# A change to a kernel

A Trainium2 kernel in raw Bass. Each change is traced through the code before it is run; then its result is given, and at the end why.

## The inputs

From the reference program:

~~~python
D_MODEL = 1024
BATCH = 1
SEQ = 256
DEPTH = 1
HEAD_DIM = 64
DILATED_GROUPS = ((128, 1), (512, 4), (2048, 16))
N_DIL = len(DILATED_GROUPS)
HEADS_PER_GROUP = 8
N_ATTN_HEADS = N_DIL * HEADS_PER_GROUP
ATTN_WIDTH = N_ATTN_HEADS * HEAD_DIM
ATTN_OUT_WIDTH = HEADS_PER_GROUP * HEAD_DIM
ATTN_BLOCK = 128
N_REL_BUCKETS = 32
REL_MAX_DISTANCE = 2048
D_INNER = 2 * D_MODEL
SSM_HEAD_DIM = 64
N_SSM_HEADS = D_INNER // SSM_HEAD_DIM
N_SSM_GROUPS = 4
HEADS_PER_SSM_GROUP = N_SSM_HEADS // N_SSM_GROUPS
D_STATE = 128
CONV_WIDTH = 4
SSD_CHUNK = 128
XBC_WIDTH = D_INNER + 2 * N_SSM_GROUPS * D_STATE
N_BRANCHES = 2
D_FF = -(-8 * D_MODEL // (3 * 256)) * 256
IN_PROJ_WIDTH = 3 * ATTN_WIDTH + D_INNER + XBC_WIDTH + N_SSM_HEADS + N_BRANCHES * D_MODEL
EPS = 1e-6
DEPTH_2 = 4
GRID_W = 64
CTX_LEN = 256
N_MIXERS = 3
D_FF_2 = 4 * D_MODEL
GLA_HEADS = 4
GLA_KEY_DIM = D_MODEL // 2
GLA_VAL_DIM = D_MODEL
GLA_DK = GLA_KEY_DIM // GLA_HEADS
GLA_DV = GLA_VAL_DIM // GLA_HEADS
def setup_inputs(seed=0):
    out = dict(first_inputs(seed))
    for name, value in second_inputs(seed + 1).items():
        if name != "x":
            out[name + "_2"] = value
    return out
def setup_inputs(seed=0):
    import zlib
    import numpy as np
    out = dict(_drawn_inputs(seed))
    spreads = {}
    factors = {'norm1_w': 2.782,
     'conv_b': 3.427,
     'ssm_norm_w': 4.72,
     'norm2_w': 3.795,
     'g_norm_mix_2': 5.091,
     'g_norm_mlp_2': 3.401,
     'gla_b_g_2': 4.261,
     'gla_g_head_2': 8.0,
     'conv_b_pw1_2': 43.289,
     'conv_b_dw_2': 37.326,
     'conv_ln_g_2': 43.538,
     'conv_ln_b_2': 178.795,
     'conv_b_pw2_2': 64.0,
     'attn_g_q_2': 28.379,
     'attn_g_k_2': 25.991,
     'd_skip': 2.9}
    for name, (base, spread) in spreads.items():
        noise = np.random.default_rng([zlib.crc32(name.encode()), seed]).standard_normal(out[name].shape)
        drawn = base * np.exp(spread * noise) if base else spread * noise
        out[name] = __import__('jax').numpy.asarray(drawn.astype(out[name].dtype))
    for name, factor in factors.items():
        out[name] = (out[name] * factor).astype(out[name].dtype)
    return out
~~~

## The kernel

This version passes the check below. Parts that the changes do not touch are left out, as marked.

~~~python
from contextlib import ExitStack
import numpy as np
import concourse.bass as bass
from concourse import mybir
F32 = mybir.dt.float32
F32R = mybir.dt.float32r
ALU = mybir.AluOpType
ACT = mybir.ActivationFunctionType
AX = mybir.AxisListType
P = 128
D = 1024
KC = D // P
S = 256
T2 = 2 * S
# ... lines 15 to 17 left out
RAW = 4
# ... lines 19 to 21 left out
HD = 64
GROUP_HEADS = 8
# ... lines 24 to 39 left out
GH = 4
DV = 256
GCH = 64
# ... lines 43 to 45 left out
QH = 16
MODC = 6 * KC
def layout(items):
    at, n = {}, 0
    for name, w in items:
        at[name] = (n, w)
        n += w
    return at, n
VEC, NVEC = layout([
# ... lines 55 to 59 left out
CST, NCST = layout([("ident", P), ("ones", P), ("tri", P), ("blocks", P), ("causal", GCH), ("anticausal", GCH),
                    ("restart", T2), ("strips", 2)])
def constants():
# ... lines 63 to 95 left out
    rope = np.zeros((P, P + 2 * S), np.float32)
# ... lines 97 to 106 left out
class Role:
    def __init__(self, eng, sems):
        self.eng, self.sems, self.n = eng, sems, {}
    def value(self, key):
        return self.n.get(key, 0)
    def next(self, name, k=1, key=None):
        key = key or "w " + name
        self.n[key] = self.n.get(key, 0) + k
        return self.sems[name], self.value(key)
    def made(self, name, k=1):
        self.n["m " + name] = self.n.get("m " + name, 0) + k
        return self.sems[name], k
    def answered(self, made, taken):
        return self.sems[taken], self.value("m " + made)
    def own(self, name):
        return self.sems[name], self.value("m " + name)
SEMS = (["raw_loaded%d" % i for i in range(RAW)] + [
    "params_loaded", "x_loaded", "rel_table", "rel_stored", "rel_loaded0", "rel_loaded1", "wg2_loaded",
    "rope_loaded", "result_ready", "stored",
    "cond_ready", "mod_ready", "mod_taken", "mod_rows", "mod_rows_taken", "hi_ready", "lo_ready", "chunk_ready", "chunk_taken", "part_ready", "part_hi", "part_lo",
    "dve_step", "act_step", "norm_input", "square_ready", "square_summed", "sum_ready", "stat_read", "rstd_ready",
    "gate_ready", "rel_rows", "cin_ready", "conv_ready",
    "scores_ready", "logits_taken", "neg_max", "exp_ready", "recip_ready", "probs_ready", "turned_ready",
    "turned_taken", "values_ready",
    "dt_abs", "dt_log", "dta_ready", "sums_ready", "xs_turned", "xs_taken", "b_turned", "b_taken",
    "toend_in", "toend_exp", "toend_ready", "state_ready", "state_taken", "cb_ready", "cb_taken",
    "spread_ready", "gap_ready", "decay_ready", "spread_exp", "mix_ready", "y_ready", "y_taken",
# ... lines 134 to 140 stand in the diff
        u.extend((what, k) for k in range(n))
    run("q", 6)
    run("k", 6)
    run("v", 6)
    run("attn_branch", 4)
    run("xbc", 12)
    run("dt", 1)
    run("z", 8)
    run("ssm", 8)
    run("gates", 8)
    run("out", 4)
    for p, n in enumerate((8, 8, 6)):
        run(("ffn_in", p), n)
        run(("ffn_out", p), 4)
    for i in range(LAYERS):
        if i % 3 == 0:
            run(("gla_g1", i // 3), 1)
            run(("gla_qk", i // 3), 4)
            run(("gla_v", i // 3), 4)
            run(("gla_r", i // 3), 4)
            run(("gla_out", i // 3), 4)
        elif i % 3 == 1:
# ... lines 163 to 170 stand in the diff
            run((("mlp_out", i), p), 4)
    ring = []
    for n, block in enumerate(u):
# ... lines 174 to 188 left out
    if what in ("q", "k", "v"):
# ... lines 190 to 200 left out
def places(ring):
    split = [p for p, (what, k) in enumerate(ring) if not is_mod(what)]
    plain = [p for p, (what, k) in enumerate(ring) if is_mod(what)]
    at = {}
    for n, p in enumerate(split):
        what, k = ring[p]
# ... lines 207 to 211 left out
def place(nc, ctx):
    b = Buffers()
    def sb(stack, name, shape, dt=F32):
        return stack.enter_context(nc.sbuf_tensor(name, shape, dt))
    b.vec = sb(ctx, "vec", [P, NVEC])
    b.cst = sb(ctx, "cst", [P, NCST])
# ... lines 218 to 221 left out
    b.part = [sb(ctx, f"part{i}", [P, T2]) for i in range(4)]
# ... lines 223 to 227 left out
    b.sg = [sb(ctx, f"sg{i}", [P, T2]) for i in range(2)]
    b.small = sb(ctx, "small", [P, 64])
# ... lines 230 to 258 left out
    b.xn = [sb(ctx, f"xn{n}", [P, KC, T2], F32R) for n in ("hi", "lo")]
    with ExitStack() as st:
        b.hid = [sb(st, f"hid{n}", [P, KC, T2], F32R) for n in ("hi", "lo")]
    with ExitStack() as st:
# ... lines 263 to 269 left out
        b.ends, b.att = two("ends", [P, 8]), two("att", [P, 4, GCH])
        b.qb0 = [sb(st, f"qb{i}", [P, T2]) for i in range(2)]
        b.kdt0 = [sb(st, f"kdt{i}", [P, 4, P]) for i in range(2)]
        b.gs2 = [[b.sg[i][:, j * DV:(j + 1) * DV] for j in range(2)] for i in range(2)]
# ... lines 274 to 277 left out
        b.tap = [sb(st, f"tap{i}", [P, T2]) for i in range(4)]
        b.taps = sb(st, "taps", [P, T2])
    with ExitStack() as st:
# ... lines 281 to 288 stand in the diff
    return b.gqk[:, h, :] if d else b.qb0[h % 2][:]
def turned_keys(b, h, d):
    return b.gqk[:, GH + h, :].rearrange("p (a t) -> p a t", t=P) if d else b.kdt0[h % 2][:]
def decay_buffers(b, h, d):
# ... lines 293 to 298 stand in the diff
    sp.dma_start(b.x[:], dram["x"]).then_inc(R.sems["x_loaded"], 16)
    sp.dma_start(b.rel[:], dram["rel"]).then_inc(R.sems["params_loaded"], 16)
    sp.dma_start(b.relb[:], dram["relb"]).then_inc(R.sems["params_loaded"], 16)
    wall, ring = dram["wall"], dram["ring"]
    split, plain, at = places(ring)
    for pos in range(len(ring)):
        if pos >= RAW:
            before = pos - RAW
            if is_mod(ring[before][0]):
                sp.wait_ge(R.sems["mod_rows"], plain.index(before) + 1)
            else:
                sp.wait_ge(R.sems["lo_ready"], split.index(before) + 1)
# ... lines 311 to 315 left out
def products(nc, b, R, pe, ring):
    mm = nc.tensor.matmul
    g = {"chunks": 0, "unit": 0, "norms": 0, "mods": 0}
    split, plain, at = places(ring)
    bank = b.bank
    cst = lambda name: b.cst[:, CST[name][0]:CST[name][0] + CST[name][1]]
    ident, ones, tri = cst("ident"), cst("ones"), cst("tri")
    def three(out, w, x, first, last):
        (wh, wl), (xh, xl) = w, x
        mm(out, wh, xh, start=first, stop=False)
        mm(out, wh, xl, start=False, stop=False)
        return mm(out, wl, xh, start=False, stop=last)
    def unit(x, t, kc=KC, k0=0, tokens_out=False, fresh=False, single=False):
        s = g["unit"] % SPL
        pe.wait_ge(*R.next("lo_ready"))
        for c in range(1 if single else 2):
# ... lines 332 to 335 left out
            if not tokens_out:
                for k in range(kc):
                    if fresh and c == 0:
                        pe.wait_ge(*R.next("part_lo"))
                    last = three(out[:, 0:t], [w[s][:, k, c * P:(c + 1) * P] for w in (b.whi, b.wlo)],
                                 [h[:, k0 + k, 0:t] for h in x], k == 0, k == kc - 1)
            else:
                tiles = t // P // 2
# ... lines 344 to 356 left out
            pe.wait_ge(R.sems["chunk_taken"], g["chunks"] - 1)
# ... lines 358 to 389 left out
    def stage(n, x, t, fresh=False, beside=None, **kw):
        for k in range(n):
            what, number = ring[split[g["unit"]]]
            unit(x, t, fresh=fresh and k == 0, **kw)
            if beside:
                beside(k)
            mod = mod_beside(what, number)
            if mod:
                mods(mod[0], 1, bank[5], 2 * GAPM if mod[0] else 0)
                if mod[1] == MODU - 1:
                    mod_sums(MODU * (mod[0] + 1) - 1, mod[0], bank[5], 0)
# ... lines 401 to 408 left out
        last = mm(bank[5 + gr][0:GROUP_HEADS, 0:384], b.relb[:, gr * GROUP_HEADS:(gr + 1) * GROUP_HEADS],
                  b.rel[:, 0:384], start=True, stop=True)
    last.then_inc(*R.made("rel_rows"))
    norm_sum(S)
    stage(6, b.xn1, S, fresh=True)
    stage(6, b.xn1, S)
    stage(6, b.xn1, S, tokens_out=True)
    pe.wait_ge(R.sems["chunk_taken"], 2 * at["attn_branch"])
    steps = [(h, qt) for h in range(GROUP_HEADS) for qt in range(2)]
    def scores(n):
        h, qt = steps[n]
        nk = P * (qt + 1)
        base = HD * (h % 2)
        if n >= 2:
            pe.wait_ge(*R.next("logits_taken"))
        for gr in range(NG):
            c = gr * 4 + h // 2
            out = bank[4][:, gr * P:(gr + 1) * P] if qt == 0 else \
                bank[6 + gr // 2][:, (gr % 2) * S:(gr % 2) * S + nk]
            last = mm(out, b.qk[base:base + HD, c, qt * P:(qt + 1) * P],
                      b.qk[base:base + HD, 12 + c, 0:nk], start=True, stop=True)
        last.then_inc(*R.made("scores_ready"))
    before = R.n["w part_lo"]
    def values(n):
        h, qt = steps[n]
        kt = qt + 1
        if n >= 8 and n % 4 == 0:
            pe.wait_ge(R.sems["part_lo"], before + h // 2 - 1)
        base = HD * (h % 2)
        for i in range(NG * kt):
            col = (i // kt) * GROUP_HEADS * HD + h * HD
            last = mm(bank[2 + (h // 2) % 2][base:base + HD, qt * P:(qt + 1) * P],
                      b.v[:, i % kt, col:col + HD], b.turned[n % 2][:, i, :], start=(i == 0),
                      stop=(i == NG * kt - 1))
        last.then_inc(*R.made("values_ready"))
    scores(0)
    for n, (h, qt) in enumerate(steps):
        if n + 1 < len(steps):
            scores(n + 1)
        kt = qt + 1
# ... lines 449 to 459 left out
    stage(4, b.ao, S, kc=4, fresh=True)
    stage(12, b.xn1, S)
    stage(1, b.xn1, S, tokens_out=True)
# ... lines 463 to 465 left out
                pe.wait_ge(R.sems["chunk_taken"], 2 * at["z"])
# ... lines 467 to 475 left out
        last = mm(bank[6][:, ct * 64 + 32:ct * 64 + 64], ones, b.dt[:, 2, ct, :], start=True, stop=True)
    last.then_inc(*R.made("sums_ready"))
    for gr in range(SSM_G):
        last = nc.tensor.transpose(bank[7][:, gr * P:(gr + 1) * P], b.xbc[:, 16 + gr, 0:P], ident)
# ... lines 480 to 526 left out
        norm_sum(S, n=4)
    stage(4, b.big, S, fresh=True)
    stage(4, b.big, S, k0=KC, fresh=True)
    stage(8, b.xn1, S)
    stage(4, b.big, S, fresh=True)
    norm_sum(S)
    for p, n in enumerate((8, 8, 6)):
        stage(n, b.xn1, S, fresh=(p == 0))
        stage(4, b.big, S, kc=n, fresh=True)
    norm_sum(S)
    def gla(i, t):
# ... lines 538 to 560 left out
        def turn(h, c, tiles, out):
            for tt in tiles:
                last = nc.tensor.transpose(out[:, tt * P:(tt + 1) * P], b.go[:, tt, c * P:(c + 1) * P], ident)
            last.then_inc(*R.made("ot_ready"))
# ... lines 565 to 571 left out
        stage(1, b.xn, T2, fresh=True, single=True)
        pe.wait_ge(R.sems["chunk_taken"], 2 * at[("gla_qk", i // 3)])
        stage(4, b.xn, T2, beside=first_gates)
        stage(4, b.xn, T2, tokens_out=True, beside=first_weights)
        for _ in slow_unit(b.xn, t):
            pass
        pe.wait_ge(R.sems["chunk_taken"], 2 * at[("gla_r", i // 3)])
        CHUNK = ((4, 5, 6, 7, 0, 1, 2, 3), (7, 6, 5, 4, 3, 2, 1, 0))
        for h in range(GH):
            ahead = h + 1 < GH
            beside = slow_unit(b.xn, t) if ahead else iter(())
# ... lines 583 to 629 left out
            for _ in beside:
# ... lines 631 to 633 left out
        for c in range(2):
            turn(GH - 1, c, range(2), (turn_bank, gate_bank)[c])
        pe.wait_ge(*R.next("ot_taken", 2))
        pe.wait_ge(R.sems["chunk_taken"], 2 * at[("gla_out", i // 3)])
        stage(4, b.xn, t, fresh=True)
    def conv():
        stage(8, b.xn, T2, fresh=True)
        pe.wait_ge(*R.next("mean_summed", KC - 1))
        mm(bank[5][:, :], ones, b.nmean[:], start=True, stop=True).then_inc(*R.made("mean_ready"))
# ... lines 643 to 700 stand in the diff
            norm_sum(t)
            return
        mods(i + 1, 2, bank[5], m)
# ... lines 704 to 719 left out
def splits_and_functions(nc, b, R, act, ring):
    fn = nc.scalar.activation
    g = {"unit": 0, "taken": 0, "part": 0}
    blocks, plain, at = places(ring)
    bank = b.bank
# ... lines 725 to 734 left out
    def part(dst, src=None, width=None, by_chunk=None):
        if by_chunk is None:
            act.wait_ge(*R.next("part_ready"))
        else:
            act.wait_ge(R.sems["chunk_taken"], by_chunk)
        src = b.part[g["part"] % 4][:, 0:width] if src is None else src
        nc.scalar.copy(dst, src).then_inc(*R.made("part_hi"))
        g["part"] += 1
    def chunk():
        act.wait_ge(*R.next("chunk_ready", 1, "evac"))
    def room():
        act.wait_ge(R.sems["chunk_taken"], R.value("evac") + (-2))
    def stage(n, body=None, last=False):
        for k in range(n):
            if not (last and k == n - 1):
                split()
            if body is None:
                R.n["evac"] = R.n.get("evac", 0) + 2
            else:
                body(k)
            g["taken"] += 1
    def bank_of(c):
        return bank[2 * (g["taken"] % SPL) + c]
    def square(c, src, t):
        if c == 2 or c >= 4:
            act.wait_ge(*R.next("square_summed"))
        fn(b.part[c % 2][:, 0:t], src, ACT.Square).then_inc(*R.made("square_ready"))
    def squares(src, t, n=KC):
        act.wait_ge(*R.next("norm_input"))
        act.wait_ge(R.sems["part_lo"], R.value("m part_hi"))
# ... lines 765 to 770 left out
                act.wait_ge(R.sems["chunk_taken"], R.value("evac"))
# ... lines 772 to 785 left out
    act.wait_ge(R.sems["dve_step"], 1)
# ... lines 787 to 794 left out
    def exponent(n):
        act.wait_ge(*R.next("neg_max"))
        nk = P * (n % 2 + 1)
        fn(b.logits[n % 2][:, :, 0:nk], b.logits[n % 2][:, :, 0:nk], ACT.Exp, bias=b.small[:, 20 + n % 2:21 + n % 2],
           accum_out=b.small[:, 24 + n % 2:25 + n % 2]).then_inc(*R.made("exp_ready"))
    for n in range(2 * GROUP_HEADS):
        exponent(n)
        act.wait_ge(*R.next("recip_ready"))
        nk = P * (n % 2 + 1)
        fn(b.logits[n % 2][:, :, 0:nk], b.logits[n % 2][:, :, 0:nk], ACT.Copy,
           scale=b.small[:, 28 + n % 2:29 + n % 2]).then_inc(*R.made("probs_ready"))
# ... lines 806 to 822 left out
    fn(ab, ab, ACT.Exp, scale=-1.0).then_inc(*R.made("act_step"))
    act.wait_ge(*R.own("act_step"))
    fn(ab, ab, ACT.Ln, bias=1.0).then_inc(*R.made("dt_log"))
# ... lines 826 to 874 left out
    def gla(i, t):
# ... lines 876 to 895 left out
        def output_norm(h, half):
            act.wait_ge(*R.next("o_ready"))
            at = 4 * h + 2 * half
            for tt in range(2):
                fn(b.modrow[:], bank[6 + half][:, tt * DV:(tt + 1) * DV], ACT.Square,
                   accum_out=b.small[:, at + tt:at + tt + 1]).then_inc(*R.made("act_step"))
# ... lines 902 to 910 left out
        def gated_parts(c, n, waits):
            for fc in range(c, c + n):
                act.wait_ge(*R.next("ot_taken", waits if fc == c else 1))
                nc.scalar.copy(b.xn[0][:, fc, 0:t], b.silu[:, fc, 0:t]).then_inc(*R.made("part_hi"))
# ... lines 915 to 958 left out
    def conv():
        def glu(k):
# ... lines 961 to 964 left out
            fn(b.sg[0][:], bank_of(1)[:], ACT.Sigmoid, bias=b.vec[:, bg:bg + 1]).then_inc(*R.made("gate_ready"))
            act.wait_ge(R.sems["chunk_taken"], R.value("evac") - 1)
            for j in range(TAPS_BESIDE):
# ... lines 968 to 971 left out
                fn(b.tap[(k * TAPS_BESIDE + j) % 4][:].rearrange("p (s t) -> p s t", s=2),
                   b.u[:, k, :, tap:tap + S], ACT.Copy, scale=b.vec[:, w:w + 1]).then_inc(*R.made("tap_product"))
        stage(8, glu)
        act.wait_ge(*R.next("mean_ready"))
        fn(b.nmean[:], bank[5][:], ACT.Copy, scale=1.0 / D).then_inc(*R.made("mean_taken"))
        squares(lambda c: b.dw[:, c, :], T2)
        rstd(T2, D)
        for c in range(KC):
            act.wait_ge(*R.next("ln_ready"))
            fn(b.sg[c % 2][:], b.dw[:, c, :], ACT.Sigmoid).then_inc(*R.made("gate_ready"))
# ... lines 982 to 1017 stand in the diff
        if i == 0:
            norm(T2)
        else:
            rstd(T2, D)
# ... lines 1022 to 1028 left out
        rstd(t, D)
        operand_parts(t)
        def hidden(k):
            for c in range(2):
                chunk()
                room()
                fn(b.sg[c][:, 0:t], bank_of(c)[:, 0:t], ACT.Relu).then_inc(*R.made("gate_ready"))
# ... lines 1036 to 1041 left out
def halves_and_mixes(nc, b, R, pool, ring, dram):
    tt = nc.gpsimd.tensor_tensor
    g = {"part": 0}
    split, plain, at = places(ring)
    def part(hi, lo, src=None, width=None):
        pool.wait_ge(*R.next("part_hi"))
        src = b.part[g["part"] % 4][:, 0:width] if src is None else src
        tt(lo, src, hi, ALU.subtract).then_inc(*R.made("part_lo"))
        g["part"] += 1
    def sum_squares(t, n=KC):
        total = b.part[2][:, 0:t]
        for c in range(1, n):
            pool.wait_ge(*R.next("square_ready", 2 if c == 1 else 1))
            if c > 1:
                pool.wait_ge(*R.own("square_summed"))
# ... lines 1057 to 1067 left out
    for h in range(GROUP_HEADS):
# ... lines 1069 to 1071 left out
        pool.dma_start(b.bias[h % 2][:], window).then_inc(R.sems[f"rel_loaded{h % 2}"], 16)
# ... lines 1073 to 1079 left out
        last = tt(b.gap[n % 2][:], b.gap[n % 2][:], b.cbm[:, gr:gr + 1, :].to_broadcast([P, 4, P]), ALU.mult)
# ... lines 1081 to 1096 left out
    for i in range(LAYERS):
# ... lines 1098 to 1100 left out
        if i % 3 == 0:
            pool.wait_ge(R.sems["chunk_taken"], 2 * at[("gla_g1", i // 3)])
# ... lines 1103 to 1105 left out
        elif i % 3 == 1:
            for k in range(KC):
                for j in range(1, TAPS_BESIDE):
                    n = k * TAPS_BESIDE + j
                    pool.wait_ge(*R.next("tap_product", 2 if j == 1 else 1))
                    if j > 1:
                        pool.wait_ge(*R.own("tap_summed"))
                    elif k:
                        pool.wait_ge(*R.own("dw_ready"))
                    tt(b.taps[:], b.tap[n % 4][:], b.tap[(n - 1) % 4][:] if j == 1 else b.taps[:], ALU.add) \
                        .then_inc(*R.made("tap_summed"))
                pool.wait_ge(*R.next("dw_partial"))
                pool.wait_ge(*R.own("tap_summed"))
                tt(b.dw[:, k, :], b.dw[:, k, :], b.taps[:], ALU.add).then_inc(*R.made("dw_ready"))
                if k:
                    pool.wait_ge(*R.own("dw_ready"))
                    if k > 1:
                        pool.wait_ge(*R.own("mean_summed"))
                    tt(b.nmean[:], b.dw[:, k, :], b.dw[:, 0, :] if k == 1 else b.nmean[:], ALU.add) \
                        .then_inc(*R.made("mean_summed"))
# ... lines 1126 to 1132 stand in the diff
        parts(KC, b.xn, t)
        for p in range(4):
            parts(KC, b.hid, t)
def vectors(nc, b, R, dve, ring):
    ttn, sct, stt, cp = nc.vector.tensor_tensor, nc.vector.tensor_scalar, nc.vector.scalar_tensor_tensor, \
        nc.vector.tensor_copy
    g = {"unit": 0, "taken": 0, "part": 0, "rows": 0}
    blocks, plain, at = places(ring)
    bank = b.bank
    def vec(name, c=0, w=1):
        o = VEC[name][0]
        if isinstance(c, int):
            return b.vec[:, o + c:o + c + w]
        return b.vec[:, bass.ds(c + o, w)]
    def cst(name):
        return b.cst[:, CST[name][0]:CST[name][0] + CST[name][1]]
# ... lines 1149 to 1152 left out
    def step(ins):
        ins.then_inc(*R.made("dve_step"))
        dve.wait_ge(*R.own("dve_step"))
    def split():
        u = g["unit"]
        dve.wait_ge(*R.next("hi_ready"))
        ttn(b.wlo[u % SPL][:], b.raw[blocks[u] % RAW][:], b.whi[u % SPL][:], ALU.subtract).then_inc(*R.made("lo_ready"))
        g["unit"] += 1
    def part(width):
        if g["part"] >= 4:
            dve.wait_ge(*R.next("part_lo"))
        g["part"] += 1
        return b.part[(g["part"] - 1) % 4][:, 0:width]
# ... lines 1166 to 1168 left out
    def chunk():
        dve.wait_ge(*R.next("chunk_ready"))
    def bank_of(c):
        return bank[2 * (g["taken"] % SPL) + c]
    def stage(n, body, last=False):
        for k in range(n):
            if not (last and k == n - 1):
                split()
            what, number = ring[blocks[g["taken"]]]
            body(k)
            g["taken"] += 1
            beside = mod_beside(what, number)
            if beside:
                take_rows(bank[5])
                if beside[1] == MODU - 1:
                    m = 2 * GAPM if beside[0] else 0
                    take_mods(beside[0], m, MODU - m, bank[5])
    def take_rows(bank_of_rows):
# ... lines 1187 to 1190 left out
        cp(b.modrow[:], bank_of_rows[:, 0:UC]).then_inc(*R.made("mod_rows_taken"))
        g["rows"] += 1
    def take_mods(layer, k, n, sums):
# ... lines 1194 to 1198 left out
        if k + n == MODU:
            dve.wait_ge(*R.own("mod_taken"))
# ... lines 1201 to 1206 left out
    def take_to(buf, t, off=0, reverse=False, scale=None):
        def body(k):
            for c in range(2):
                chunk()
                dst, src = at_chunk(buf, k * 2 + (off + c)), bank_of(c)[:, 0:t]
                if reverse:
                    dst = dst.rearrange("p (a t) -> p a t", t=P)
                    src = src.rearrange("p (a t) -> p a t", t=P)[:, :, ::-1]
                if scale is None:
                    cp(dst, src).then_inc(*R.made("chunk_taken"))
                else:
                    sct(dst, src, scale, None, ALU.mult).then_inc(*R.made("chunk_taken"))
        return body
    def x_ready():
        cp(b.small[:, 62:63], b.small[:, 63:64]).then_inc(*R.made("norm_input"))
# ... lines 1222 to 1243 left out
        last = ttn(b.reltab[:, gr, :], bank[5 + gr][0:GROUP_HEADS, 0:384],
                   b.rel[0:GROUP_HEADS, 384 * (gr + 1):384 * (gr + 2)], ALU.add)
# ... lines 1246 to 1248 left out
    stage(6, take_to(b.qk, S, reverse=True))
    stage(6, take_to(b.qk, S, off=12))
# ... lines 1251 to 1256 left out
    def front(n):
        h, qt = n // 2, n % 2
        nk = P * (qt + 1)
        L = b.logits[n % 2]
        dve.wait_ge(*R.next("scores_ready"))
        if qt == 0:
            dve.wait_ge(*R.next(f"rel_loaded{h % 2}", 16))
        o = P - P * qt
        if qt == 0:
            stt(L[:, :, 0:nk], bank[4][:, 0:NG * P].rearrange("p (g k) -> p g k", g=NG), HD ** -0.5,
                b.bias[h % 2][:, :, o:o + nk], ALU.mult, ALU.add).then_inc(*R.made("logits_taken"))
        else:
            stt(L[:, 0:2, :], bank[6][:].rearrange("p (g k) -> p g k", g=2), HD ** -0.5,
                b.bias[h % 2][:, 0:2, o:o + nk], ALU.mult, ALU.add).then_inc(*R.made("dve_step"))
            stt(L[:, 2, :], bank[7][:, 0:nk], HD ** -0.5, b.bias[h % 2][:, 2, o:o + nk],
                ALU.mult, ALU.add).then_inc(*R.made("logits_taken"))
            dve.wait_ge(*R.own("dve_step"))
        dve.wait_ge(*R.own("logits_taken"))
        step(nc.vector.tensor_reduce(b.small[:, 16 + n % 2:17 + n % 2], L[:, :, 0:nk], AX.XY, ALU.max))
        sct(b.small[:, 20 + n % 2:21 + n % 2], b.small[:, 16 + n % 2:17 + n % 2], -1.0, None, ALU.mult) \
            .then_inc(*R.made("neg_max"))
    def pair(c):
        dve.wait_ge(*R.next("values_ready", 4))
        cp(part(S).rearrange("p (a t) -> p a t", t=P),
           bank[2 + c % 2][:, 0:S].rearrange("p (a t) -> p a t", t=P)[:, :, ::-1]).then_inc(*R.made("part_ready"))
    front(0)
    for n in range(16):
        kt = n % 2 + 1
# ... lines 1285 to 1292 left out
        last = cp(turned[:, 0:n0, :], bank[0][:, 0:n0 * P].rearrange("p (a t) -> p a t", t=P))
# ... lines 1294 to 1302 left out
    def conv4(k):
        for c in range(2):
            dve.wait_ge(*R.next("cin_ready"))
            R.n["w chunk_ready"] += 1
            ch = k * 2 + c
# ... lines 1308 to 1335 left out
        last = stt(b.dt[:, 2, ct, :], b.dt[:, 3, ct, :], -1.0, b.dt[:, 7, 0, :], ALU.mult, ALU.mult)
# ... lines 1337 to 1346 left out
        last = cp(b.dt[:, 4 + s, :, :], bank[6][:, 0:128].rearrange("p (c s h) -> p s c h", c=2, s=2)[:, s, :, :])
# ... lines 1348 to 1374 left out
    for n in range(16):
# ... lines 1376 to 1379 left out
        for c in range(2):
            ch = quad * 2 + c
# ... lines 1382 to 1396 left out
    for gr in range(SSM_G):
        x_ready()
        dve.wait_ge(*R.next("rstd_ready"))
        for c in range(4):
            ch = 4 * gr + c
# ... lines 1402 to 1413 left out
    def take_gates(k):
        for c in range(2):
            R.n["w chunk_ready"] += 1
            dve.wait_ge(*R.next("gate_ready"))
            ch = 2 * (k % 4) + c
# ... lines 1419 to 1468 left out
    def add_gated(i, v, t):
        def body(k):
            for c in range(2):
                chunk()
                for s, o in streams(t):
                    ch = 2 * k + c
# ... lines 1475 to 1478 left out
    def gla(i, t):
# ... lines 1480 to 1526 left out
        def scale_output(h, half):
            dve.wait_ge(*R.next("osq_ready"))
            for tt in (2 * half, 2 * half + 1):
                col = 32 + 4 * h + tt
# ... lines 1531 to 1546 left out
        def qk(k):
            for c in range(2):
                chunk()
                ch = 2 * k + c
                scale = (D // 2 // GH) ** -0.5 if k < 2 else 1.0
# ... lines 1552 to 1556 left out
        def vtake(k):
            for c in range(2):
                chunk()
                cp(b.gv[:, 2 * c:2 * c + 2, k * UC:(k + 1) * UC], bank_of(c)[:].rearrange("p (a n) -> p a n", a=2)) \
                    .then_inc(*R.made("chunk_taken"))
            if k == 0:
                dve.wait_ge(*R.own("chunk_taken"))
                decay(0, 0)
                decay(0, 1)
            elif k < 3:
                take_weights(0, k - 1)
# ... lines 1568 to 1622 left out
    def conv(i):
        for c in range(KC):
            for o in (0, PADT + S):
                nc.vector.memset(b.u[:, c, :, o:o + PADT], 0.0).then_inc(*R.made("dve_step"))
        dve.wait_ge(*R.own("dve_step"))
        def glu(k):
# ... lines 1629 to 1631 left out
            stt(u, bank_of(0)[:].rearrange("p (s t) -> p s t", s=2), vec("pw1_b", k),
                b.sg[0][:].rearrange("p (s t) -> p s t", s=2), ALU.add, ALU.mult).then_inc(*R.made("chunk_taken"))
            chunk()
            dve.wait_ge(*R.own("chunk_taken"))
            acc = b.dw[:, k, :].rearrange("p (s t) -> p s t", s=2)
            w = lambda tap: vec("dw_w", k * TAPS + tap)
            sct(acc, b.u[:, k, :, 0:S], w(0), vec("dw_b", k), ALU.mult, ALU.add).then_inc(*R.made("chunk_taken"))
            dve.wait_ge(*R.own("chunk_taken"))
# ... lines 1640 to 1647 left out
        for c in range(KC):
            ttn(b.dw[:, c, :], b.dw[:, c, :], b.nmean[:], ALU.subtract).then_inc(*R.made("dve_step"))
        x_ready()
        dve.wait_ge(*R.next("rstd_ready"))
# ... lines 1652 to 1658 left out
        def take(k):
            for c in range(2):
                chunk()
                ch = 2 * k + c
                step(sct(b.sg[c][:], bank_of(c)[:], vec("pw2_b", ch), None, ALU.add))
                for s, o in streams(T2):
                    last = stt(b.x[:, ch, o:o + S], b.sg[c][:, o:o + S], mcol(i, 2, ch, s),
                               b.x[:, ch, o:o + S], ALU.mult, ALU.add)
                last.then_inc(*R.made("chunk_taken"))
        stage(4, take)
    def silu(c):
# ... lines 1670 to 1722 stand in the diff
        t = S if i == LAYERS - 1 else T2
        norm_mod(i, 0, T2)
# ... lines 1725 to 1731 left out
        def hidden(k):
            for c in range(2):
                chunk()
# ... lines 1735 to 1740 left out
    cp(b.small[:, 60:61], b.small[:, 63:64]).then_inc(*R.made("result_ready"))
# ... lines 1742 to 1748 left out
        sems = {n: ctx.enter_context(nc.semaphore(n)) for n in SEMS}
# ... lines 1750 to 1765 left out
def lay_out(a):
# ... lines 1767 to 1773 left out
    cols = {
# ... lines 1775 to 1781 left out
        "g_k": np.tile(a["attn_g_k_2"][0], 2)[:, None],
# ... lines 1783 to 1785 left out
    vec = np.concatenate([cols[n] for n in VEC], axis=1)
# ... lines 1787 to 1798 left out
    att = a["attn_w_qkv_2"][0]
    kv = D + 4 * HD
    def one(what, k):
# ... lines 1802 to 1842 left out
        if what == "ssm":
            return a["w_ssm_branch"][0][(k // 4) * D:(k // 4 + 1) * D, (k % 4) * UC:(k % 4 + 1) * UC]
# ... lines 1845 to 1847 left out
            return a["w_out"][0][:, c]
        if what == "pw1":
            w = a["conv_w_pw1_2"][0]
# ... lines 1851 to 1860 stand in the diff
        return a["attn_w_out_2"][0][:, c]
    plan = unit_plan()
    wall = np.empty((len(plan), P, UW), np.float32)
    for n, (what, k) in enumerate(plan):
# ... lines 1865 to 1871 left out
    cst, rel, rope = constants()
    return {"x": x, "vec": vec, "cst": cst, "rel": rel, "relb": relb, "wall": wall, "wg2": wg2, "rope": rope}
# ... lines 1874 to 1885 left out
~~~

## The check

Each version is built for the chip and then run in the instruction-level simulator with its race detector on. The run must end, and the outputs must be finite and agree with the reference within bounds. A version can fail by a data race, a semaphore race, a deadlock, NaN or inf, wrong values, a read of memory that it has not written, or a refusal by the build. The simulator fills memory that was never written with NaN and refuses most reads of bytes that still belong to an earlier tile.

## Change 1, to the kernel above

~~~diff
--- before.py
+++ after.py
@@ -134,7 +134,7 @@
     "zg_ready", "z_ready", "zlog_ready", "cum_ready", "expb_ready", "gaps_ready", "kd_exp", "kd_ready",
     "kdt_ready", "kdt_taken", "att_ready", "att_taken", "s_ready", "s_taken", "o_ready", "o_taken", "osq_ready",
     "ot_ready", "ot_taken", "tap_product", "tap_summed", "dw_partial", "dw_ready", "mean_summed", "mean_ready", "mean_taken", "centred", "ln_ready",
-    "head_squares", "heads_summed", "qstat_read", "qn_ready", "rot_ready", "rot_taken"])
+    "diag_ready", "head_squares", "heads_summed", "qstat_read", "qn_ready", "rot_ready", "rot_taken"])
 def unit_plan():
     u = []
     def run(what, n):
@@ -163,8 +163,9 @@
             run("pw1", 8)
             run("pw2", 4)
         else:
-            run("att_qk", 6)
+            run("att_k", 2)
             run("att_v", 1)
+            run("att_q", 4)
             run("att_out", 4)
         for p in range(4):
             run((("mlp_in", i), p), 4)
@@ -281,8 +282,9 @@
         b.rope = sb(st, "rope", [P, P + 2 * S])
         b.aqk = sb(st, "aqk", [P, 12, T2])
         b.av = sb(st, "av", [P, 4, UC])
-        b.prob = [sb(st, f"prob{i}", [P, T2]) for i in range(3)]
-        b.pt = [sb(st, f"pt{i}", [P, 4, P]) for i in range(2)]
+        b.prob = [[sb(st, f"prob{i}{j}", [P, T2]) for j in range(2)] for i in range(2)]
+        b.pt = [[sb(st, f"pt{i}{j}", [P, 4, P]) for j in range(2)] for i in range(2)]
+        b.diag = [[sb(st, f"diag{i}{j}", [P, P]) for j in range(2)] for i in range(2)]
     b.bank = [ctx.enter_context(nc.psum_tensor(f"bank{i}", [P, 512], F32)) for i in range(8)]
     return b
 def gated_queries(b, h, d):
@@ -293,6 +295,9 @@
     if (h, d) == (0, 1):
         return [b.silu[:, KC - 1 - n, :] for n in range(5)]
     return [a[:] for a in b.part] + [b.rstd[:]]
+HEADS_OF_BLOCK = ((8, 9), (10, 11), (), (0, 1), (2, 3), (4, 5), (6, 7))
+PAIR_STEPS = [(j, qt) for j in range(QH // 2) for qt in (0, 2, 1, 3)]
+SCORE_BANKS, TURNED_BANKS, VALUE_BANKS = ((0, 1), (6, 7)), (4, 5), (2, 3)
 def loads(nc, b, dram, R, sp):
     sp.dma_start(b.vec[:], dram["vec"]).then_inc(R.sems["params_loaded"], 16)
     sp.dma_start(b.cst[:], dram["cst"]).then_inc(R.sems["params_loaded"], 16)
@@ -643,58 +648,81 @@
         norm_sum(T2)
         stage(4, b.xn, T2, fresh=True)
     def attention():
-        stage(6, b.xn, T2, fresh=True)
-        stage(1, b.xn, T2, tokens_out=True)
+        pe.wait_ge(R.sems["rope_loaded"], 16)
+        def head_sums(u):
+            for n, c in enumerate(HEADS_OF_BLOCK[u]):
+                pe.wait_ge(*R.next("head_squares"))
+                if u:
+                    pe.wait_ge(*R.next("qstat_read"))
+                mm(bank[4 + n][:, :], cst("blocks"), b.part[n][:, :], start=True, stop=True) \
+                    .then_inc(*R.made("heads_summed"))
+        def rotate(u):
+            for n, c in enumerate(HEADS_OF_BLOCK[u]):
+                pe.wait_ge(*R.next("qn_ready"))
+                if u:
+                    pe.wait_ge(*R.next("rot_taken"))
+                mm(bank[6 + n][:, 0:S], b.rope[:, 0:P], b.aqk[:, c, 0:S], start=True, stop=True) \
+                    .then_inc(*R.made("rot_ready"))
+        def heads_before(u):
+            if u >= 1:
+                head_sums(u - 1)
+            if u >= 2:
+                rotate(u - 2)
+        def scores(n):
+            j, qt = PAIR_STEPS[n]
+            keys = slice(0, T2) if qt < 2 else slice(S, T2)
+            if n >= 2:
+                pe.wait_ge(*R.next("exp_ready", 2))
+            for odd in range(2):
+                base = HD * odd
+                mm(bank[SCORE_BANKS[n % 2][odd]][:, 0:keys.stop - keys.start],
+                   b.aqk[base:base + HD, j, qt * P:(qt + 1) * P],
+                   b.aqk[base:base + HD, 8 + j // 2, keys], start=True, stop=True).then_inc(*R.made("scores_ready"))
+        def turn(n):
+            tiles = 4 if PAIR_STEPS[n][1] < 2 else 2
+            for odd in range(2):
+                pe.wait_ge(*R.next("diag_ready"))
+                if n:
+                    pe.wait_ge(*R.next("turned_taken"))
+                for i in range(tiles):
+                    last = mm(bank[TURNED_BANKS[odd]][:, i * P:(i + 1) * P],
+                              b.prob[n % 2][odd][:, i * P:(i + 1) * P], b.diag[n % 2][odd][:], start=True, stop=True)
+                last.then_inc(*R.made("turned_ready"))
+        def values(n):
+            j, qt = PAIR_STEPS[n]
+            tiles = range(4) if qt < 2 else range(2, 4)
+            pe.wait_ge(R.sems["turned_taken"], turned_before + 2 * (n + 1))
+            if n % 4 == 0 and j >= 2:
+                pe.wait_ge(R.sems["part_lo"], parts_before + j - 1)
+            for i, kt in enumerate(tiles):
+                for odd in range(2):
+                    base = HD * odd
+                    last = mm(bank[VALUE_BANKS[j % 2]][base:base + HD, qt * P:(qt + 1) * P],
+                              b.av[:, kt, (j // 2) * HD:(j // 2 + 1) * HD], b.pt[n % 2][odd][:, i, :],
+                              start=(i == 0), stop=(i == len(tiles) - 1))
+            last.then_inc(*R.made("values_ready"))
+        stage(2, b.xn, T2, fresh=True, beside=heads_before)
+        stage(1, b.xn, T2, tokens_out=True, beside=lambda k: heads_before(2))
+        stage(4, b.xn, T2, beside=lambda k: heads_before(3 + k))
         pe.wait_ge(R.sems["chunk_taken"], 2 * at["att_out"])
-        pe.wait_ge(R.sems["rope_loaded"], 16)
-        for c in range(12):
-            pe.wait_ge(*R.next("head_squares"))
-            if c >= 2:
-                pe.wait_ge(*R.next("qstat_read"))
-            mm(bank[4 + c % 2][:, :], cst("blocks"), b.part[c % 2][:, :], start=True, stop=True) \
-                .then_inc(*R.made("heads_summed"))
-            pe.wait_ge(*R.next("qn_ready"))
-            if c >= 2:
-                pe.wait_ge(*R.next("rot_taken"))
-            mm(bank[6 + c % 2][:, 0:S], b.rope[:, 0:P], b.aqk[:, c, 0:S], start=True, stop=True) \
-                .then_inc(*R.made("rot_ready"))
+        scores(0)
+        head_sums(6)
+        rotate(5)
+        rotate(6)
+        pe.wait_ge(*R.next("rot_taken", 2))
+        scores(1)
         pe.wait_ge(*R.next("qstat_read", 2))
-        pe.wait_ge(*R.next("rot_taken", 2))
-        steps = [(h, qt) for h in range(QH) for qt in range(4)]
-        score_bank, turned_bank = (4, 5, 1), (6, 7)
-        def scores(n):
-            h, qt = steps[n]
-            base = HD * (h % 2)
-            keys = slice(0, T2) if qt < 2 else slice(S, T2)
-            mm(bank[score_bank[n % 3]][:, 0:keys.stop - keys.start],
-               b.aqk[base:base + HD, h // 2, qt * P:(qt + 1) * P],
-               b.aqk[base:base + HD, 8 + h // 4, keys], start=True, stop=True).then_inc(*R.made("scores_ready"))
-        def values(n):
-            h, qt = steps[n]
-            tiles = range(4) if qt < 2 else range(2, 4)
-            pe.wait_ge(*R.next("turned_taken"))
-            if n % 8 == 0 and n >= 16:
-                pe.wait_ge(R.sems["part_lo"], before + h // 2 - 1)
-            base = HD * (h % 2)
-            for i, kt in enumerate(tiles):
-                last = mm(bank[2 + (h // 2) % 2][base:base + HD, qt * P:(qt + 1) * P],
-                          b.av[:, kt, (h // 4) * HD:(h // 4 + 1) * HD], b.pt[n % 2][:, i, :],
-                          start=(i == 0), stop=(i == len(tiles) - 1))
-            last.then_inc(*R.made("values_ready"))
-        before = R.n["w part_lo"]
-        scores(0)
-        scores(1)
-        for n, (h, qt) in enumerate(steps):
-            if n + 2 < len(steps):
+        turned_before, parts_before = R.value("w turned_taken"), R.value("w part_lo")
+        R.next("exp_ready", 2 * GROUP_HEADS)
+        for n in range(len(PAIR_STEPS)):
+            if n + 2 < len(PAIR_STEPS):
                 scores(n + 2)
-            pe.wait_ge(*R.next("probs_ready"))
-            for i in range(4 if qt < 2 else 2):
-                last = nc.tensor.transpose(bank[turned_bank[n % 2]][:, i * P:(i + 1) * P],
-                                           b.prob[n % 3][:, i * P:(i + 1) * P], ident)
-            last.then_inc(*R.made("turned_ready"))
+            turn(n)
             if n:
                 values(n - 1)
-        values(len(steps) - 1)
+        R.next("turned_taken", 2)
+        R.next("exp_ready", 4)
+        values(len(PAIR_STEPS) - 1)
         stage(4, b.xn, T2, fresh=True)
     def gap_sum(i, t, m):
         if i == LAYERS - 1:
@@ -982,36 +1010,50 @@
             part(b.xn[0][:, c, :], width=T2)
         stage(4, taken_squares(T2))
     def attention():
-        stage(7)
-        act.wait_ge(*R.next("norm_input"))
-        for c in range(12):
-            fn(b.part[c % 2][:], b.aqk[:, c, :], ACT.Square).then_inc(*R.made("head_squares"))
-            act.wait_ge(*R.next("heads_summed"))
-            if c >= 2:
-                act.wait_ge(*R.next("qn_ready"))
-            fn(b.sg[c % 2][:], bank[4 + c % 2][:], ACT.Ln, bias=b.small[:, 63:64], scale=1.0 / HD) \
-                .then_inc(*R.made("qstat_read"))
-            act.wait_ge(*R.own("qstat_read"))
-            fn(b.sg[c % 2][:], b.sg[c % 2][:], ACT.Exp, scale=-0.5).then_inc(*R.made("rstd_ready"))
-        steps = [(h, qt) for h in range(QH) for qt in range(4)]
-        score_bank = (4, 5, 1)
+        def head_rstd(u):
+            for n, c in enumerate(HEADS_OF_BLOCK[u]):
+                act.wait_ge(*R.next("heads_summed"))
+                if u:
+                    act.wait_ge(*R.next("qn_ready"))
+                fn(b.sg[n][:], bank[4 + n][:], ACT.Ln, bias=b.small[:, 63:64], scale=1.0 / HD) \
+                    .then_inc(*R.made("qstat_read"))
+                act.wait_ge(*R.own("qstat_read"))
+                fn(b.sg[n][:], b.sg[n][:], ACT.Exp, scale=-0.5).then_inc(*R.made("rstd_ready"))
+        def head_squares(u):
+            if u:
+                head_rstd(u - 1)
+            for n, c in enumerate(HEADS_OF_BLOCK[u]):
+                R.n["evac"] += 1
+                act.wait_ge(R.sems["chunk_taken"], R.value("evac"))
+                fn(b.part[n][:], b.aqk[:, c, :], ACT.Square).then_inc(*R.made("head_squares"))
+            if not HEADS_OF_BLOCK[u]:
+                R.n["evac"] += 2
         def exponent(n):
-            nk = T2 if steps[n][1] < 2 else S
+            nk = T2 if PAIR_STEPS[n][1] < 2 else S
             act.wait_ge(*R.next("neg_max"))
-            fn(b.prob[n % 3][:, 0:nk], bank[score_bank[n % 3]][:, 0:nk], ACT.Exp,
-               bias=b.small[:, 20 + n % 3:21 + n % 3], scale=HD ** -0.5,
-               accum_out=b.small[:, 24 + n % 3:25 + n % 3]).then_inc(*R.made("exp_ready"))
-        exponent(0)
-        for n, (h, qt) in enumerate(steps):
-            if n + 1 < len(steps):
-                exponent(n + 1)
-            nk = T2 if qt < 2 else S
+            for odd in range(2):
+                col = 2 * (n % 2) + odd
+                fn(b.prob[n % 2][odd][:, 0:nk], bank[SCORE_BANKS[n % 2][odd]][:, 0:nk], ACT.Exp,
+                   bias=b.small[:, 20 + col:21 + col], scale=HD ** -0.5,
+                   accum_out=b.small[:, 24 + col:25 + col]).then_inc(*R.made("exp_ready"))
+        def diagonal(n):
             act.wait_ge(*R.next("recip_ready"))
-            fn(b.prob[n % 3][:, 0:nk], b.prob[n % 3][:, 0:nk], ACT.Copy,
-               scale=b.small[:, 28 + n % 3:29 + n % 3]).then_inc(*R.made("probs_ready"))
-            if n % 8 == 1 and n > 1:
-                part(b.xn[0][:, n // 8 - 1, :], width=T2)
+            o = CST["ident"][0]
+            for odd in range(2):
+                col = 28 + 2 * (n % 2) + odd
+                fn(b.diag[n % 2][odd][:], b.cst[:, o:o + P], ACT.Copy, scale=b.small[:, col:col + 1]) \
+                    .then_inc(*R.made("diag_ready"))
+        stage(2, head_squares)
+        stage(1, lambda k: head_squares(2))
+        stage(4, lambda k: head_squares(3 + k))
+        head_rstd(6)
+        for n in range(len(PAIR_STEPS)):
+            exponent(n)
+            diagonal(n)
+            if n >= 5 and n % 4 == 1:
+                part(b.xn[0][:, n // 4 - 1, :], width=T2)
         part(b.xn[0][:, KC - 1, :], width=T2)
+        R.next("qn_ready", 2)
         stage(4, taken_squares(T2))
     for i in range(LAYERS):
         t = S if i == LAYERS - 1 else T2
@@ -1126,7 +1168,7 @@
             sum_squares(T2)
             parts(KC, b.xn, T2)
         else:
-            pool.wait_ge(R.sems["chunk_taken"], 2 * at["att_qk"] + 4)
+            pool.wait_ge(R.sems["chunk_taken"], 2 * at["att_k"] + 2)
             pool.dma_start(b.rope[:], dram["rope"]).then_inc(R.sems["rope_loaded"], 16)
             parts(KC, b.xn, T2)
         sum_squares(t)
@@ -1670,53 +1712,79 @@
         dve.wait_ge(*R.next("gate_ready"))
         ttn(part(T2), b.dw[:, c, :], b.sg[c % 2][:], ALU.mult).then_inc(*R.made("part_ready"))
     def attention(i):
-        stage(6, take_to(b.aqk, T2))
-        def vtake(k):
-            for c in range(2):
+        cos, sin = b.rope[:, P:P + S], b.rope[:, P + S:P + 2 * S]
+        def scale_heads(u):
+            for n, c in enumerate(HEADS_OF_BLOCK[u]):
+                dve.wait_ge(*R.next("rstd_ready"))
+                stt(b.aqk[:, c, :], b.aqk[:, c, :], vec("g_q" if c < 8 else "g_k"), b.sg[n][:], ALU.mult,
+                    ALU.mult).then_inc(*R.made("qn_ready"))
+        def take_rotated(u):
+            for n, c in enumerate(HEADS_OF_BLOCK[u]):
+                dve.wait_ge(*R.next("rot_ready"))
+                ttn(b.part[2][:, 0:S], bank[6 + n][:, 0:S], sin, ALU.mult).then_inc(*R.made("dve_step"))
+                step(ttn(b.part[2][:, S:T2], b.aqk[:, c, 0:S], cos, ALU.mult))
+                ttn(b.aqk[:, c, 0:S], b.part[2][:, 0:S], b.part[2][:, S:T2], ALU.add).then_inc(*R.made("rot_taken"))
+                dve.wait_ge(*R.own("rot_taken"))
+        def take_heads(u):
+            for n, ch in enumerate(HEADS_OF_BLOCK[u]):
                 chunk()
-                cp(b.av[:, 2 * c:2 * c + 2, :], bank_of(c)[:].rearrange("p (a n) -> p a n", a=2)) \
-                    .then_inc(*R.made("chunk_taken"))
-        stage(1, vtake)
-        x_ready()
-        dve.wait_ge(R.sems["rope_loaded"], 16)
-        cos, sin = b.rope[:, P:P + S], b.rope[:, P + S:P + 2 * S]
-        for c in range(12):
-            dve.wait_ge(*R.next("rstd_ready"))
-            stt(b.aqk[:, c, :], b.aqk[:, c, :], vec("g_q" if c < 8 else "g_k"), b.sg[c % 2][:], ALU.mult,
-                ALU.mult).then_inc(*R.made("qn_ready"))
-            dve.wait_ge(*R.next("rot_ready"))
-            ttn(b.part[2][:, 0:S], bank[6 + c % 2][:, 0:S], sin, ALU.mult).then_inc(*R.made("dve_step"))
-            step(ttn(b.part[2][:, S:T2], b.aqk[:, c, 0:S], cos, ALU.mult))
-            ttn(b.aqk[:, c, 0:S], b.part[2][:, 0:S], b.part[2][:, S:T2], ALU.add).then_inc(*R.made("rot_taken"))
-        steps = [(h, qt) for h in range(QH) for qt in range(4)]
-        score_bank, turned_bank = (4, 5, 1), (6, 7)
-        def front(n):
-            nk = T2 if steps[n][1] < 2 else S
-            dve.wait_ge(*R.next("scores_ready"))
-            m = b.small[:, 16 + n % 3:17 + n % 3]
-            step(nc.vector.tensor_reduce(m, bank[score_bank[n % 3]][:, 0:nk], AX.X, ALU.max))
-            sct(b.small[:, 20 + n % 3:21 + n % 3], m, -(HD ** -0.5), None, ALU.mult).then_inc(*R.made("neg_max"))
+                cp(b.aqk[:, ch, :], bank_of(n)[:]).then_inc(*R.made("chunk_taken"))
+            if not HEADS_OF_BLOCK[u]:
+                for c in range(2):
+                    chunk()
+                    cp(b.av[:, 2 * c:2 * c + 2, :], bank_of(c)[:].rearrange("p (a n) -> p a n", a=2)) \
+                        .then_inc(*R.made("chunk_taken"))
+            if u >= 2:
+                if u == 2:
+                    dve.wait_ge(R.sems["rope_loaded"], 16)
+                take_rotated(u - 2)
+            if u >= 1:
+                dve.wait_ge(*R.own("chunk_taken"))
+                scale_heads(u - 1)
+        def maxima(n):
+            nk = T2 if PAIR_STEPS[n][1] < 2 else S
+            dve.wait_ge(*R.next("scores_ready", 2))
+            col = 2 * (n % 2)
+            for odd in range(2):
+                nc.vector.tensor_reduce(b.small[:, 16 + col + odd:17 + col + odd],
+                                        bank[SCORE_BANKS[n % 2][odd]][:, 0:nk], AX.X, ALU.max) \
+                    .then_inc(*R.made("dve_step"))
+            dve.wait_ge(*R.own("dve_step"))
+            sct(b.small[:, 20 + col:22 + col], b.small[:, 16 + col:18 + col], -(HD ** -0.5), None, ALU.mult) \
+                .then_inc(*R.made("neg_max"))
         def inverse(n):
-            dve.wait_ge(*R.next("exp_ready"))
-            nc.vector.reciprocal(b.small[:, 28 + n % 3:29 + n % 3], b.small[:, 24 + n % 3:25 + n % 3]) \
+            col = 2 * (n % 2)
+            dve.wait_ge(*R.next("exp_ready", 2))
+            nc.vector.reciprocal(b.small[:, 28 + col:30 + col], b.small[:, 24 + col:26 + col]) \
                 .then_inc(*R.made("recip_ready"))
-        def pair(c):
-            dve.wait_ge(*R.next("values_ready", 8))
-            cp(part(T2), bank[2 + c % 2][:]).then_inc(*R.made("part_ready"))
-        front(0)
-        front(1)
-        inverse(0)
-        for n, (h, qt) in enumerate(steps):
-            if n + 1 < len(steps):
-                inverse(n + 1)
-            if n + 2 < len(steps):
-                front(n + 2)
-            nt = 4 if qt < 2 else 2
-            dve.wait_ge(*R.next("turned_ready"))
-            cp(b.pt[n % 2][:, 0:nt, :], bank[turned_bank[n % 2]][:, 0:nt * P].rearrange("p (a t) -> p a t", t=P)) \
-                .then_inc(*R.made("turned_taken"))
-            if n % 8 == 0 and n:
-                pair(n // 8 - 1)
+        def take_turned(n):
+            nt = 4 if PAIR_STEPS[n][1] < 2 else 2
+            for odd in range(2):
+                dve.wait_ge(*R.next("turned_ready"))
+                cp(b.pt[n % 2][odd][:, 0:nt, :],
+                   bank[TURNED_BANKS[odd]][:, 0:nt * P].rearrange("p (a t) -> p a t", t=P)) \
+                    .then_inc(*R.made("turned_taken"))
+        def pair(j):
+            dve.wait_ge(*R.next("values_ready", 4))
+            cp(part(T2), bank[VALUE_BANKS[j % 2]][:]).then_inc(*R.made("part_ready"))
+        stage(2, take_heads)
+        stage(1, lambda k: take_heads(2))
+        stage(4, lambda k: take_heads(3 + k))
+        maxima(0)
+        take_rotated(5)
+        scale_heads(6)
+        take_rotated(6)
+        for n in range(len(PAIR_STEPS)):
+            if n == 0:
+                inverse(0)
+            if n + 1 < len(PAIR_STEPS):
+                maxima(n + 1)
+            if n:
+                take_turned(n - 1)
+                inverse(n)
+            if n >= 5 and n % 4 == 1:
+                pair(n // 4 - 1)
+        take_turned(len(PAIR_STEPS) - 1)
         pair(KC - 1)
         stage(4, add_gated(i, 2, T2))
     for i in range(LAYERS):
@@ -1851,10 +1919,10 @@
             return np.concatenate([w[:, k * P:(k + 1) * P], w[:, D + k * P:D + (k + 1) * P]], axis=1)
         if what == "pw2":
             return a["conv_w_pw2_2"][0][:, c]
-        if what == "att_qk":
-            if k < 4:
-                return att[:, c]
-            heads = [att[:, D + (2 * (k - 4) + n) * HD:D + (2 * (k - 4) + n + 1) * HD] for n in range(2)]
+        if what == "att_q":
+            return att[:, c]
+        if what == "att_k":
+            heads = [att[:, D + (2 * k + n) * HD:D + (2 * k + n + 1) * HD] for n in range(2)]
             return np.concatenate([heads[0], heads[0], heads[1], heads[1]], axis=1)
         if what == "att_v":
             return att[:, kv:kv + UC]
~~~

### Trace

1. The diff, hunk by hunk.
- `SEMS`: adds "diag_ready".
- `unit_plan`: "att_qk" 6, "att_v" 1 becomes "att_k" 2, "att_v" 1, "att_q" 4.
- `place`: `b.prob` grows from 3 to 4 tiles, `b.pt` from 2 to 4, and `b.diag` is new, 4 tiles [P, P].
- Module constants: `HEADS_OF_BLOCK`, `PAIR_STEPS`, and the bank tables (scores 0, 1 and 6, 7; turned 4, 5; values 2, 3).
- `products.attention`: the `rope_loaded` wait moves, head norms and rotations go beside the stages, and score, turn and value loops work on head pairs.
- `splits_and_functions.attention`: squares and rstd by block, `exponent` in pairs, `diagonal`.
- `halves_and_mixes`: the rope load waits for `2 * at["att_k"] + 2` instead of `2 * at["att_qk"] + 4`.
- `vectors.attention`: `take_heads`, `scale_heads`, `take_rotated`, `maxima`, `inverse`, `take_turned`, `pair`.
- `lay_out.one`: weights under the names "att_q" and "att_k".

2. Names and plan. The attention layer is i = 2 (i % 3 is neither 0 nor 1). Unit order is k0, k1, v, q0..q3, then 4 of att_out. `HEADS_OF_BLOCK` gives block 0 chunks 8, 9; block 1 10, 11; block 2 none; blocks 3..6 0..7. `one("att_k", k)` uses `2 * k + n`, which equals the old `2 * (k - 4) + n` at k = 4, 5. Weights and destinations agree.

3. Space. `b.prob` adds 2 KiB, `b.pt` 4 KiB and `b.diag` 2 KiB per partition. The printed members of this stack reach about 48.5 KiB. Lines around the stacks are left out, so the total cannot be formed; the growth is 8 KiB inside one alternative layout. Nothing printed points to a refusal.

4. The moved rope wait. PE now has, as its first attention line, `pe.wait_ge(R.sems["rope_loaded"], 16)`. Only after it come the inner definitions, which emit nothing, and then `stage(2, b.xn, T2, fresh=True, beside=heads_before)`. Does anything raise `rope_loaded` before PE issues the first k block? The only printed increment is in `halves_and_mixes`: `pool.dma_start(b.rope[:], dram["rope"]).then_inc(R.sems["rope_loaded"], 16)`. Just before it stands `pool.wait_ge(R.sems["chunk_taken"], 2 * at["att_k"] + 2)`.

5. What value does that need? The lines of `places` that fill `at` are left out, so its meaning has to come from its uses. In `gla`, PE runs `pe.wait_ge(R.sems["chunk_taken"], 2 * at[("gla_qk", i // 3)])` directly before issuing the four "gla_qk" units. If `at` were the index of the last of these, that wait would need chunks PE had yet to make, and the passing kernel would stop. So `at` is the index of a name's first unit, and 2 * `at` is the number of chunks taken before it. The same reading fits `2 * at["att_out"]`, which follows all seven q, k, v units and precedes att_out.

6. With N = `at["att_k"]`, the Pool wait is met at 2N + 2. Chunks before k0 bring `chunk_taken` to 2N. Numbers 2N + 1 and 2N + 2 come from DVE in `take_heads(0)`: `chunk()`, then `cp(b.aqk[:, ch, :], bank_of(n)[:]).then_inc(*R.made("chunk_taken"))` for chunks 8 and 9. `chunk()` waits on `chunk_ready`, which PE raises at the end of a unit's chunk. PE's k0 unit stands behind the rope wait on PE's own queue.

7. Could earlier surplus increments bring the counter to 2N + 2? The conv stage is one place with several increments: `glu` raises it at the `stt` on u and at the `sct` on acc, two per unit; lines 1640 to 1647 are left out. In the passing kernel PE's `slow_unit` paces itself by `g["chunks"] - 1` and attention waits exactly `2 * at["att_out"]` before reading `b.aqk`; ACT's `evac` is also kept at two per unit. The printed accounting leaves no surplus of two.

8. Could the first rope increment be left over from elsewhere? `rope_loaded` names a single load, and LAYERS reaches one attention layer only: the last layer after it is i = 3, a GLA layer by `i % 3 == 0` and the printed `t = S if i == LAYERS - 1`. No printed line raises it earlier. In the version before, PE's wait stood after `stage(6, ...)`, `stage(1, ...)` and the `att_out` wait, so the six k and q blocks had already passed and Pool's threshold of 2N + 4 was reachable.

9. The cycle is therefore: PE waits for rope at 16; Pool waits for `chunk_taken` at 2N + 2; DVE waits for `chunk_ready` of k0; that comes from PE matmuls after the wait. ACT also stops: `head_squares(0)` waits for `chunk_taken` at `evac` + 1. SP can load raw blocks ahead but raises nothing in the cycle. The Trainium skill has each engine running its own instruction stream, synchronised only by semaphores, so a blocked wait on PE is passed by nothing behind it.

10. The remaining places, briefly. In `take_heads` the evacuation of block u precedes `take_rotated(u - 2)`, and `scale_heads(u - 1)` precedes `rotate(u - 1)` one trip later; those waits are met by increments issued earlier in each stream. `scores` puts odd and even heads in separate banks, and reuse after n = 2 waits for two `exp_ready`; `R.next("exp_ready", 2 * GROUP_HEADS)` skips the 16 of the first attention before that.

11. `values` accumulates two groups interleaved in one bank, at partitions 0..63 and 64..127. The skill's PSUM page clears bits per bank and 32-partition quadrant, so neither start clears the other's bits.

12. `turn` multiplies probabilities by `diag`, the identity scaled per row: prob.T @ diag gives the normalised transpose, each column q scaled by its own reciprocal. Its diagonal is in fp32 with start and stop both set, which is legal. The result is right if reached.

13. Ranking. Steps 4 to 9 describe a wait that no schedule can satisfy, met before any of the new attention arithmetic runs. Everything before it, through layer 1, is unchanged. The forecast is a hang at the start of the attention layer, with PE, Pool, DVE and ACT each waiting on the next.

Verdict before the run: it deadlocks (chance of passing: 4 in 100).

### Result

The version deadlocked.

~~~text
DeadlockException: Deadlock detected!
simulate(): machine quiescent with 12 timeline(s) still parked — deadlock:
  Core 0: PL waits for DVE, DVE waits for PE, PE waits for PL.
  Core 0: PL is stuck at I-23187 (DMACopy, kernel.py:1172): chunk_taken (Sem122) is 380 and must be >= 382. DVE I-26872 (TensorCopy, kernel.py:1731) would add 1, but DVE is stuck at it; 182 more instructions would add to it.
  Core 0: DVE is stuck at I-26872 (TensorCopy, kernel.py:1731): chunk_ready (Sem121) is 380 and must be >= 381. PE I-12634 (Matmult, kernel.py:332) would add 1, but comes 25 instructions after I-12602, where PE is stuck; 182 more instructions would add to it.
  Core 0: PE is stuck at I-12602 (EventSemaphore, just before kernel.py:330): rope_loaded (Sem111) is 0 and must be >= 16. PL I-23187 (DMACopy, kernel.py:1172) would add 16, but PL is stuck at i
~~~

## Trying a fix

Step 9 found this cycle. PE's `rope_loaded` wait (0, needs 16) holds back the matmul that gives DVE `chunk_ready` 381; Pool's DMA needs `chunk_taken` 382 and it stands at 380. The message is cut in its last line, about PE.

~~~diff
--- before.py
+++ after.py
@@ -649,5 +649,4 @@
         stage(4, b.xn, T2, fresh=True)
     def attention():
-        pe.wait_ge(R.sems["rope_loaded"], 16)
         def head_sums(u):
             for n, c in enumerate(HEADS_OF_BLOCK[u]):
@@ -668,4 +667,6 @@
                 head_sums(u - 1)
             if u >= 2:
+                if u == 2:
+                    pe.wait_ge(R.sems["rope_loaded"], 16)
                 rotate(u - 2)
         def scores(n):
~~~

By block 2 PE has issued both key units and the value unit, so DVE can take the first key block and release Pool's load. The wait still precedes `rotate(0)`, the first PE read of `b.rope`. Space and counts stay the same. The pair loop has never run; its printed waits balance, including the reuse of `b.prob` through `inverse`. Left-out uses of bank 5 by `mods` remain the main risk. Chance of passing: 83 in 100.

The patched version passed the check.

The run confirms that the patched version ends with no deadlock or race reported and with outputs within bounds; it was not run on a chip. The patch cures the fault: PE's wait now stands directly before `rotate(0)`, its first read of `b.rope`, and nothing of the change is given up. The wait could also stand inside `rotate` for block 0. The forecast's worry about bank 5 rested on left-out lines; the run showed no fault there.

## Why change 1 failed

The rule, from the code: a wait must not precede, on its own queue, work that its increment depends on. In the kernel before the change the same wait followed both stages and the `att_out` wait, so PE had already issued the units that Pool's threshold counts. A chip would hang too: the Trainium skill names unsatisfiable semaphore waits as a cause of hangs.

The trace in hindsight. The forecast was right. Step 4 asked the deciding question and steps 6 and 9 closed it.

Step 13 is false in "PE, Pool, DVE and ACT each waiting on the next": the ring has three members, PE, Pool and DVE. ACT only waits on DVE's `chunk_taken`, as step 9 itself has it.

Step 5 inferred the meaning of `at` from its uses, and step 7 rested on left-out lines of `glu`. The counter at 380 against 382 bears out both: two increments were missing, with no surplus. Step 8's count of layers rested on the unprinted value of LAYERS; the message's 0 for `rope_loaded` settles that nothing had raised it earlier. The pass of the patched version bears out the forecast's other half, that the new attention arithmetic is right once it is reached.

To carry over. When a wait is moved ahead of other work on its queue, follow the start condition of the instruction that raises its semaphore, here a load, back through the other engines, and check that it does not need a result of the work now behind the wait.
